# A change to a kernel

A Trainium2 kernel in raw Bass for eight cores. Each change is traced through the code before it is run; then its result is given, and at the end why.

## The inputs

From the reference program:

~~~python
D_MODEL = 1024
BATCH = 8
SEQ = 2048
DEPTH = 2
GRID_W = 64
CTX_LEN = 256
HEAD_DIM = 64
D_MIX = D_MODEL
A_WIDTH = D_MIX // 4
B_WIDTH = 3 * D_MIX // 8
C_WIDTH = D_MIX - A_WIDTH - B_WIDTH
A_BLOCKS = A_WIDTH // HEAD_DIM
B_HEADS = B_WIDTH // HEAD_DIM
C_HEADS = C_WIDTH // HEAD_DIM
CONV_W = 4
CONV_PAD_LEFT = 2
LRU_C = 8.0
GLA_RANK = 16
GLA_TAU = 16.0
CHUNK = 64
D_FF = 4 * D_MODEL
POS_BASE = 10000.0
EPS = 1e-6
SPLIT_SIZES = [A_WIDTH] * 2 + [B_WIDTH] * 4 + [GLA_RANK] + [C_WIDTH] * 4 + [C_HEADS] * 4
D_IN = sum(SPLIT_SIZES)
def setup_inputs(seed: int = 0) -> dict:
    key = jax.random.key(seed)
    ks = jax.random.split(key, 24)
    def nrm(k, shape, s):
        return s * jax.random.normal(k, shape, jnp.float32)
    x = nrm(ks[0], (BATCH, SEQ, D_MODEL), 1.0)
    c = nrm(ks[1], (BATCH, D_MODEL), 1.0)
    ctx = nrm(ks[2], (BATCH, CTX_LEN, D_MODEL), 1.0)
    c_ctx = nrm(ks[3], (D_MODEL,), 1.0)
    ada_w = nrm(ks[4], (DEPTH, D_MODEL, 6 * D_MODEL), D_MODEL ** -0.5)
    ada_b = nrm(ks[5], (DEPTH, 6 * D_MODEL), 0.01)
    norm1_g = 1.0 + nrm(ks[6], (DEPTH, D_MODEL), 0.02)
    norm2_g = 1.0 + nrm(ks[7], (DEPTH, D_MODEL), 0.02)
    w_in = nrm(ks[8], (DEPTH, D_MODEL, D_IN), D_MODEL ** -0.5)
    conv_w = nrm(ks[9], (DEPTH, CONV_W, A_WIDTH), CONV_W ** -0.5)
    conv_b = nrm(ks[10], (DEPTH, A_WIDTH), 0.01)
    lru_gate_w = nrm(ks[11], (DEPTH, 2, 2, A_BLOCKS, HEAD_DIM, HEAD_DIM), HEAD_DIM ** -0.5)
    lru_gate_b = nrm(ks[12], (DEPTH, 2, 2, A_WIDTH), 0.01)
    p = jax.random.uniform(ks[13], (DEPTH, 2, A_WIDTH), jnp.float32, 0.9, 0.999)
    lru_lambda = jnp.log(p) - jnp.log1p(-p)
    gla_w2 = nrm(ks[14], (DEPTH, 2, GLA_RANK, B_WIDTH), GLA_RANK ** -0.5)
    gla_b2 = 2.0 + nrm(ks[15], (DEPTH, 2, B_WIDTH), 0.1)
    i_bias = nrm(ks[16], (DEPTH, 2, C_HEADS), 0.1)
    f_bias = jnp.linspace(3.0, 6.0, C_HEADS, dtype=jnp.float32) + nrm(ks[17], (DEPTH, 2, C_HEADS), 0.1)
    mlstm_gate_b = jnp.stack([i_bias, f_bias], axis=2)
    head_norm_g = 1.0 + nrm(ks[18], (DEPTH, D_MIX), 0.02)
    w_out = nrm(ks[19], (DEPTH, D_MIX, D_MODEL), D_MIX ** -0.5)
    mlp_w1 = nrm(ks[20], (DEPTH, D_MODEL, D_FF), D_MODEL ** -0.5)
    mlp_w2 = nrm(ks[21], (DEPTH, D_FF, D_MODEL), D_FF ** -0.5)
    final_g = 1.0 + nrm(ks[22], (D_MODEL,), 0.02)
    return {"x": x, "c": c, "ctx": ctx, "c_ctx": c_ctx, "ada_w": ada_w, "ada_b": ada_b,
            "norm1_g": norm1_g, "norm2_g": norm2_g, "w_in": w_in, "conv_w": conv_w, "conv_b": conv_b,
            "lru_gate_w": lru_gate_w, "lru_gate_b": lru_gate_b, "lru_lambda": lru_lambda,
            "gla_w2": gla_w2, "gla_b2": gla_b2, "mlstm_gate_b": mlstm_gate_b, "head_norm_g": head_norm_g,
            "w_out": w_out, "mlp_w1": mlp_w1, "mlp_w2": mlp_w2, "final_g": final_g}
~~~

## The kernel

This version passes the check below. Parts that the changes do not touch are left out, as marked.

~~~python
import math
import numpy as np
import concourse.bass as bass
import concourse.mybir as mybir
from concourse.bass_utils import run_bass_kernel_spmd
F32 = mybir.dt.float32
BF16 = mybir.dt.bfloat16
I32 = mybir.dt.int32
AF = mybir.ActivationFunctionType
ALU = mybir.AluOpType
D = 1024
TL = 2048
TC = 256
T = TL + TC
NCH = T // 128
DEPTH = 2
# ... lines 17 to 92 left out
class Sig:
# ... lines 94 to 98 left out
    def up(self, *key):
        self.n += 1
        self.counts[key] = self.n
        return self.sem, 1
    def landed(self, *key):
        self.n += 16
        self.counts[key] = self.n
        return self.sem, 16
    def at(self, *key):
        return self.sem, (self.counts[key] if self.strict else self.counts.get(key, 0))
class Slots:
    def __init__(self):
        self.by = {}
    def swap(self, slot, sig, *key):
        old = self.by.get(slot)
        self.by[slot] = (sig, key)
# ... lines 115 to 118 left out
CHUNKS = [(0, 256, 1)] + [(256 + 512 * i, 512, 0) for i in range(4)]
GROUPS = 8
ORDERS = [list(range(NCH)), [1, 0] + list(range(NCH - 1, 1, -1))]
PASSES = [[(0, 768, [(0, 256, 1), (256, 512, 0)])] + [(t, 768, [(t, 384, 0), (t + 384, 384, 0)]) for t in (768, 1536)],
          [(t, 768, [(t, 384, 0), (t + 384, 384, 0)]) for t in (256, 1024)] + [(1792, 512, [(1792, 512, 0)])]]
# ... lines 124 to 129 stand in the diff
    nc = bass.Bass('TRN2', target_bir_lowering=False)
    def din(name, shape):
        return nc.dram_tensor(name, list(shape), F32, kind='ExternalInput').ap()
    x_d = din('x', [TL, D]); ctx_d = din('ctx', [TC, D]); cc_d = din('cc', [128, 16])
    adaw_d = din('ada_w', [DEPTH, D, 6 * D]); win_d = din('w_in', [DEPTH, D, DIN])
    wg24_d = din('wg24', [DEPTH, D, 120]); sel_d = din('sel', [128, 12 * 128]); gatew_d = din('gatew', [DEPTH, 128, 8 * 128])
    w2_d = din('gla_w2', [DEPTH, 2, 16, 384]); wout_d = din('w_out', [DEPTH, D, D])
    w1_d = din('mlp_w1', [DEPTH, D, DFF]); wm2_d = din('mlp_w2', [DEPTH, DFF, D])
    prm_d = din('prm', [DEPTH, 128, NPRM]); fg_d = din('fg', [128, D]); cst_d = din('cst', [128, NCST])
# ... lines 139 to 143 left out
    at = [base]
    size = {F32: 4, BF16: 2, I32: 4}
    def tile(name, cols, dt=F32, off=None):
        if off is None:
            off = at[0]
            at[0] = off + (cols * size[dt] + 31) // 32 * 32
        assert off + cols * size[dt] <= nc.sbuf_usable_end, (name, off)
        return nc.alloc_sbuf_tensor_at(name, [128, cols], dt, offset=off)[:, :], off
    def v3(ap, b):
        return ap.rearrange('p (a b) -> p a b', b=b)
    def sig(name):
        return Sig(nc, name, counts, strict)
    IDf, _ = tile('IDf', 128)
    CB_, _ = tile('CB', 7 * 128, BF16); CB = v3(CB_, 128)
    IDb, MASKF, MASKB, ONESb, BLK64, EAb, EBb = [CB[:, i, :] for i in range(7)]
    MASKS = [MASKF, MASKB]
    PRM_, _ = tile('PRM', DEPTH * NPRM); PRM = v3(PRM_, NPRM)
    CCT, _ = tile('CCT', 16)
    CCb_, _ = tile('CCb', 16, BF16); CCb = v3(CCb_, 2)
    MOD_, _ = tile('MOD', DEPTH * 96); MOD = MOD_.rearrange('p (l a b) -> p l a b', l=DEPTH, b=2)
    A1_, _ = tile('A1', DEPTH * 16); A1 = A1_.rearrange('p (l a b) -> p l a b', l=DEPTH, b=2)
    A2_, _ = tile('A2', DEPTH * 16); A2 = A2_.rearrange('p (l a b) -> p l a b', l=DEPTH, b=2)
    EPSC, _ = tile('EPSC', 4)
    KAP_, _ = tile('KAP', DEPTH * 8); KAP = KAP_.rearrange('p (l a b) -> p l a b', l=DEPTH, b=2)
    NB_, _ = tile('NB', DEPTH * 18); NB = v3(NB_, 18)
    SS, _ = tile('SS', 4)
    SEL_, _ = tile('SEL', 12 * 128, BF16); SEL = v3(SEL_, 128)
    Wl_, _ = tile('Wl', 8 * 16, BF16); Wl = v3(Wl_, 16)
    W2_, _ = tile('W2', 768, BF16); W2 = W2_[0:16]
    BUF = [tile('BUF%d' % i, 8 * T, BF16) for i in range(2)]
    STREAM = [v3(b[0], T) for b in BUF]
    R = at[0]
    psum = nc.alloc_psum_tensor('psum', [128, 4096], F32)
    def ps(off, n, dt=F32, np_=128):
        if dt == F32:
            return psum[0:np_, off:off + n]
        return psum[0:np_, off:off + (n + 1) // 2].bitcast(dt)[:, 0:n]
    XP = psum[:, 256:256 + T]
    def prm(l, name, i=0):
        o, _ = PC[name]
        return PRM[:, l, o + i:o + i + 1]
    at[0] = R
    H2_, h2_off = tile('H2', 8 * 768, BF16); H2 = v3(H2_, 768)
    A1X, _ = tile('A1X', 8 * 768, BF16)
    RING = [tile('RING%d' % i, 4096, BF16)[0] for i in range(NR)]
    XT1_, _ = tile('XT1', 8 * 768)
    TM = [tile('TM%d' % i, 512)[0] for i in range(2)]
    TN = [tile('TN%d' % i, 512)[0] for i in range(2)]
    RS, _ = tile('RS', 768)
    XT0_, _ = tile('XT0', 8 * 768)
    XT = [v3(XT0_, 768), v3(XT1_, 768)]
    MIXEND = at[0]
    WO_, wo_off = tile('WO', 8 * D, BF16); WO = v3(WO_, D)
    A1Y = [tile('A1Y%d' % i, 24 * 768, BF16, BUF[i][1])[0] for i in range(2)]
    LASTB = v3(tile('LASTB', 4 * T, F32, BUF[(DEPTH - 1 + 1) % 2][1])[0], T // 2)
# ... lines 199 to 204 left out
    at[0] = h2_off
    Wx = [v3(tile('Wx%d' % i, 1024, BF16)[0], 128) for i in range(2)]
    Wga = [v3(tile('Wga%d' % i, 1024, BF16)[0], 128) for i in range(2)]
# ... lines 208 to 214 stand in the diff
        t, off = tile('XC%d' % a, T); XC.append(t)
        Ha.append(tile('Ha%d' % a, T, F32, off)[0])
        t, off = tile('XCb%d' % a, T, BF16); XCb.append(t)
        SQA.append(tile('SQA%d' % a, T, BF16, off)[0])
    RA = [tile('RA%d' % d, T)[0] for d in range(2)]
    IM = [tile('IM%d' % d, T)[0] for d in range(2)]
    E2 = [tile('E2%d' % i, 512)[0] for i in range(2)]
# ... lines 222 to 227 stand in the diff
    VA_, _ = tile('VA', T, BF16); VA = v3(VA_, 128)
    VB_, _ = tile('VB', T, BF16); VB = v3(VB_, 128)
    OUT, _ = tile('OUT', T); PL, _ = tile('PL', T)
    QDs = [tile('QD%d' % i, T, BF16)[0] for i in range(2)]
    KDs = [tile('KD%d' % i, T, BF16)[0] for i in range(2)]
    KTs = [v3(tile('KT0', T, BF16, qb_off)[0], 128), v3(tile('KT1', T, BF16, kb_off)[0], 128)]
    DECs = [tile('DEC%d' % i, NCH)[0] for i in range(2)]
# ... lines 235 to 243 left out
    at[0] = R + 12544
    XL_, _ = tile('XL', 8 * T); XL = v3(XL_, T)
    RSs = [tile('RSs%d' % i, 512)[0] for i in range(2)]
    TMPs = [tile('TMP%d' % i, 512)[0] for i in range(3)]
    CST, _ = tile('CST', NCST)
    PIDX = CST[:, 896:897]; RIDX = CST[:, 897:929]; CIDX = CST[:, 929:993]
    POSR_, _ = tile('POSR', 4 * 32); POSR = v3(POSR_, 32)
    POSC_, _ = tile('POSC', 4 * 64); POSC = v3(POSC_, 64)
    FRQ, _ = tile('FRQ', 2)
    PTI, _ = tile('PTI', 64, I32); PTF, _ = tile('PTF', 64); PTA = [tile('PTA%d' % i, 64)[0] for i in range(8)]
    assert at[0] <= wo_off + 4096
    at[0] = wo_off + 4096
# ... lines 256 to 263 stand in the diff
    d_aw = [sig('d_aw%d' % i) for i in range(3)]
    d_sel = sig('d_sel'); d_w2g = sig('d_w2g'); d_wl = sig('d_wl'); d_w24 = sig('d_w24'); d_gw = sig('d_gw')
    d_wx = [sig('d_wx%d' % i) for i in range(2)]; d_wga = [sig('d_wga%d' % i) for i in range(2)]
    d_wb = {(i, n): sig('d_wb%d%s' % (i, n)) for i in range(2) for n in 'qkvg'}
    d_wo = sig('d_wo'); d_bg = [sig('d_bg%d' % i) for i in range(DEPTH)]; d_ring = [sig('d_ring%d' % i) for i in range(NR)]
    d_out = [sig('d_out%d' % i) for i in range(2)]
    pe_x = sig('pe_x'); pe_ada = sig('pe_ada'); pe_norm = sig('pe_norm'); pe_lr = sig('pe_lr')
    pe_ga = sig('pe_ga'); pe_gp = sig('pe_gp'); pe_mlp = sig('pe_mlp'); pe_fin = sig('pe_fin')
    v_load = sig('v_load'); v_ada = sig('v_ada'); v_norm = sig('v_norm'); v_lr = sig('v_lr')
    v_ga = sig('v_ga'); v_gp = sig('v_gp'); v_mlp = sig('v_mlp'); v_fin = sig('v_fin')
# ... lines 274 to 279 stand in the diff
        return a_ga if g < 2 else a_gp
    def grp_pe(g):
        return pe_ga if g < 2 else pe_gp
    def kind_of(g):
# ... lines 284 to 291 left out
    def sync_program(e):
        e.dma_start(out=CST, in_=cst_d).then_inc(*d_cst.landed())
        for l in range(DEPTH):
            e.dma_start(out=PRM[:, l, :], in_=prm_d[l]).then_inc(*d_prm.landed(l))
        e.dma_start(out=CCT, in_=cc_d).then_inc(*d_cc.landed())
        for it in range(NCH):
            if it >= 3:
                e.wait_ge(*pe_x.at(it - 3, 1))
            src = ctx_d[it * 128:(it + 1) * 128, :] if it < 2 else x_d[(it - 2) * 128:(it - 1) * 128, :]
            e.dma_start(out=ST[it % 3], in_=src).then_inc(*d_st[it % 3].landed(it))
        for c, (t0, n, _) in enumerate(CHUNKS):
# ... lines 303 to 323 left out
    def tensor_program(e):
        banks = Slots()
        def take(b, *freed):
            free(e, banks.swap(b, *freed))
        def chain(out, pairs):
            for i, (lhsT, rhs) in enumerate(pairs):
                inst = e.matmul(out, lhsT=lhsT, rhs=rhs, start=(i == 0), stop=(i == len(pairs) - 1))
            return inst
        e.wait_ge(*d_cst.at())
        e.wait_ge(*v_load.at('cb'))
        for it in range(NCH):
            e.wait_ge(*d_st[it % 3].at(it))
            for half in range(2):
                b = (it * 2 + half) % 4
                take(b, v_load, 'x', it, half)
                for q in range(4):
                    k = half * 4 + q
                    inst = e.transpose(ps(b * 512 + q * 128, 128), ST[it % 3][:, k * 128:(k + 1) * 128], IDf)
# ... lines 342 to 353 left out
        def turn():
# ... lines 355 to 357 left out
            for q in range(4):
                inst = e.transpose(ps(7 * 512 + q * 2, 2), MR[j % 2][0:2, q * 128:(q + 1) * 128], IDf[0:2, 0:2])
# ... lines 360 to 366 left out
                chain(ps(c % 4 * 512, n), [(BLK64, SQ[:, t0:t0 + n])]).then_inc(*pe.up('hn', l, g, c))
        ada(4)
        turn()
        for c, (t0, n, _) in enumerate(CHUNKS):
# ... lines 371 to 374 left out
        for l in range(DEPTH):
            HT = STREAM[l % 2]; Y = STREAM[(l + 1) % 2]
            def proj(W, M, c):
                t0, n, _ = CHUNKS[c]
                return [(W[:, k, 0:M], HT[:, k, t0:t0 + n]) for k in range(8)]
# ... lines 380 to 383 left out
                chain(ps(c % 4 * 512, n, np_=16), proj(Wl, 16, c)).then_inc(*pe_lr.up('lr', l, c))
# ... lines 385 to 400 left out
            def lru_gates(a, blocks):
                for c, (t0, n, _) in enumerate(CHUNKS):
                    e.wait_ge(*g_ga.at('xcb', l, a, c))
                    for d in range(2):
                        for w in range(2):
                            b = d * 2 + w
                            take(b, a_ga, 'sr' if w == 0 else 'si', l, a, c, d)
                            chain(ps(b * 512, n), [(GW[:, a * 4 + d * 2 + w, :], XCb[a][:, t0:t0 + n])]).then_inc(*pe_ga.up('r' if w == 0 else 'i', l, a, c, d))
# ... lines 409 to 418 left out
            if l == 0:
                ada(5)
            lru_gates(1, [0, 0, 0, 0, 0])
            if l == 0:
# ... lines 423 to 429 stand in the diff
                    b = u[0] % 4
                    u[0] += 1
                    take(b, *freed)
                    return b * 512
                wb = WB[g % 2]
                e.wait_ge(*d_wb[g % 2, 'q'].at(l, g))
                for c, (t0, n, _) in enumerate(CHUNKS):
                    b = nxt(a_gp, 'q', l, g, c)
                    chain(ps(b, n), proj(wb['q'], 128, c)).then_inc(*pe_gp.up('q', l, g, c))
                e.wait_ge(*d_wb[g % 2, 'k'].at(l, g))
                for c, (t0, n, _) in enumerate(CHUNKS):
                    b = nxt(v_gp, 'k', l, g, c)
                    chain(ps(b, n), proj(wb['k'], 128, c)).then_inc(*pe_gp.up('k', l, g, c))
                e.wait_ge(*d_wb[g % 2, 'v'].at(l, g))
                for cb in range(0, NCH, 4):
                    b = nxt(v_gp, 'v1', l, g, cb)
                    for c in range(cb, min(cb + 4, NCH)):
                        inst = chain(ps(b + (c - cb) * 128, 128), [(HT[:, k, c * 128:(c + 1) * 128], wb['v'][:, k, :]) for k in range(8)])
                    inst.then_inc(*pe_gp.up('v', l, g, cb))
# ... lines 449 to 468 left out
                for d in range(2):
                    for cb in range(0, NCH, 4):
# ... lines 471 to 475 left out
                        for c in range(cb, min(cb + 4, NCH)):
                            inst = e.transpose(ps(b, 512, BF16)[:, (c - cb) * 128:(c - cb + 1) * 128], KDs[d][:, c * 128:(c + 1) * 128], IDb)
# ... lines 478 to 485 left out
                    e.matmul(ps(2560, 128), lhsT=KDs[d][64:128, t], rhs=QDs[d][64:128, t], start=True, stop=True).then_inc(*pe_gp.up('sc', l, g, d, i))
# ... lines 487 to 494 left out
                def outputs(d, i):
# ... lines 496 to 507 left out
                    s0, s1 = SCbs[d][:, i % 2, 0:128], SCbs[d][:, i % 2, 128:256]
                    inst = chain(ps(b * 512, 128), [(Sbs[d][:, i % 2, :], QDs[d][:, t]), (VA[:, c, :], s0), (VB[:, c, :], s1)])
                    if kd == 1:
                        if i > 0:
                            e.wait_ge(*g_gp.at('nsb', l, g, d, i - 1))
                        inst = chain(ps(b * 512 + 128, 128), [(nSbs[d][:, i % 2, :], QDs[d][:, t]), (EAb, s0), (EBb, s1)])
# ... lines 514 to 531 left out
            def sums2(p):
                for s, (t0, n, _) in enumerate(passes[p][2]):
# ... lines 534 to 536 left out
                    chain(ps(s * 512, n), [(ONESb, H2[:, k, o:o + n]) for k in range(8)]).then_inc(*pe_mlp.up('s2', l, p, s))
            def after(p, f):
                if l < DEPTH - 1:
                    if f == 9:
                        for s, (t0, n, _) in enumerate(passes[p][2]):
                            e.wait_ge(*a_mlp.at('sq1', l, p, s))
                            take(4 + s, a_mlp, 'ln1', l, p, s)
                            chain(ps((4 + s) * 512, n), [(ONESb, Y[:, k, t0:t0 + n]) for k in range(8)]).then_inc(*pe_mlp.up('s1', l, p, s))
                elif f % 5 == 2 and f // 5 < passes[p][1] // 128:
                    j = f // 5
                    if j == 0:
                        e.wait_ge(*v_mlp.at('x', l, p, 7, last_n(l, p)))
                    for half in range(2):
                        b = 4 + j % 2 * 2 + half
                        take(b, a_fin if half else a_fin, 'sq', p, j)
# ... lines 552 to 558 stand in the diff
            for p, (p0, pn, subs) in enumerate(passes):
                ns = len(subs)
                for f in range(32):
                    u = f // 4
# ... lines 563 to 565 left out
                    for s, (t0, n, _) in enumerate(subs):
# ... lines 567 to 570 left out
                        chain(ps(b * 512, n), [(v3(RING[i % NR], 512)[:, k, f % 4 * 128:f % 4 * 128 + 128], H2[:, k, t0 - p0:t0 - p0 + n]) for k in range(8)]).then_inc(*pe_mlp.up('w1', l, p, f, s))
                    if p > 0:
                        after(p - 1, f)
                for q in range(4):
                    for f in range(32):
# ... lines 576 to 579 left out
                        for kt in range(2):
                            for s, (t0, n, _) in enumerate(subs):
# ... lines 582 to 586 left out
                                inst = e.matmul(ps(b * 512, n), lhsT=v3(RING[i % NR], 256)[:, f % 16, kt * 128:(kt + 1) * 128], rhs=a1t(l, f, t0 - p0, n),
# ... lines 588 to 599 left out
    def vector_program(e):
        def tt(out, in0, in1, op):
            return e.tensor_tensor(out=out, in0=in0, in1=in1, op=op)
        def ts(out, in0, s1, s2, op0, op1=None):
# ... lines 604 to 606 left out
        def stt(out, in0, sc, in1, op0, op1):
            return e.scalar_tensor_tensor(out=out, in0=in0, scalar=sc, in1=in1, op0=op0, op1=op1)
        def scan(out, d0, d1, init):
            return e.tensor_tensor_scan(out=out, data0=d0, data1=d1, initial=init, op0=ALU.mult, op1=ALU.add)
# ... lines 611 to 671 left out
                e.tensor_copy(out=MR[j % 2][0:2, :], in_=ps(6 * 512, 512, np_=2)).then_inc(*v_ada.up('row', j))
# ... lines 673 to 703 left out
        for c, (t0, n, s_) in enumerate(CHUNKS):
# ... lines 705 to 714 left out
        for l in range(DEPTH):
            HT = STREAM[l % 2]; Y = STREAM[(l + 1) % 2]
# ... lines 717 to 726 left out
                e.tensor_copy(out=LRT[:, t0:t0 + n], in_=ps(c % 4 * 512, n, np_=16)).then_inc(*v_lr.up('lr', l, c))
# ... lines 728 to 734 left out
            def conv(a):
                o, _ = PC['convw']
                e.wait_ge(*a_ga.at('id', l, a, 4))
                for c, (t0, n, _) in enumerate(CHUNKS):
                    lo, hi = (0, TC) if c == 0 else (TC, T)
# ... lines 740 to 745 left out
            def recur(a):
                for d in range(2):
# ... lines 748 to 754 left out
                    else:
                        scan(IM[1][:, 0:TC][:, ::-1], RA[1][:, 0:TC][:, ::-1], IM[1][:, 0:TC][:, ::-1], 0.0).then_inc(*v_ga.up('scanc', l, a))
                        e.wait_ge(*v_ga.at('scanc', l, a))
                        scan(IM[1][:, TC:T][:, ::-1], RA[1][:, TC:T][:, ::-1], IM[1][:, TC:T][:, ::-1], IM[1][:, 0:1]).then_inc(*v_ga.up('scan', l, a, 1))
                e.wait_ge(*v_ga.at('scan', l, a, 1))
                tt(Ha[a], IM[0], IM[1], ALU.add).then_inc(*v_ga.up('h', l, a))
# ... lines 761 to 770 left out
            head_norm(l, 0, Ha[0], Y, RSA)
            recur(1)
            head_norm(l, 1, Ha[1], Y, RSA)
            if l == 0:
                e.wait_ge(*v_ada.at('mod', 2 * NADA - 1))
# ... lines 776 to 782 stand in the diff
                    b = u[0] % 4
                    u[0] += 1
                    return b * 512
                for c, (t0, n, _) in enumerate(CHUNKS):
                    e.wait_ge(*pe_gp.at('k', l, g, c))
# ... lines 788 to 791 left out
                for cb in range(0, NCH, 4):
                    nb4 = min(4, NCH - cb)
                    e.wait_ge(*pe_gp.at('v', l, g, cb))
                    e.tensor_copy(out=V1[:, cb:cb + nb4, 0:128], in_=v3(ps(nxt(), nb4 * 128), 128)).then_inc(*v_gp.up('v1', l, g, cb))
                for d in range(2):
                    u[0] += 5
                    for c in range(NCH):
                        plc = PL[:, c * 128:(c + 1) * 128]
                        e.wait_ge(*a_gp.at('pl', l, g, d, 4))
# ... lines 801 to 826 left out
                    e.tensor_copy(out=KTs[1][:, cb:cb + nb4, :], in_=v3(ps(nxt(), nb4 * 128, BF16), 128)).then_inc(*v_gp.up('kt', l, g, cb))
                for d in range(2):
                    if kd == 1:
                        e.memset(nSbs[d], 0.0)
                    inst = e.memset(Sbs[d], 0.0)
# ... lines 832 to 861 left out
                def add(d, i):
# ... lines 863 to 958 left out
    def scalar_program(e):
        def act(out, in_, func, bias=None, scale=None):
            kw = {}
            if bias is not None:
                kw['bias'] = bias
            if scale is not None:
                kw['scale'] = scale
            return e.activation(out=out, in_=in_, func=func, **kw)
# ... lines 967 to 969 left out
        act(FRQ, FRQ, AF.Exp, scale=-math.log(10000.0) / 256.0).then_inc(*a_load.up('frq'))
# ... lines 971 to 993 left out
        for c, (t0, n, s_) in enumerate(CHUNKS):
            e.wait_ge(*v_load.at('x', (t0 + n) // 128 - 1, 1))
            for k in range(8):
                inst = act(STREAM[0][:, k, t0:t0 + n], XL[:, k, t0:t0 + n], AF.Square)
# ... lines 998 to 1001 left out
            rs = RSs[c % 2][:, 0:n]
            act(rs, ps(c % 4 * 512, n), AF.Ln, bias=EPSC[:, 0:1], scale=1.0 / D).then_inc(*a_norm.up('ln', 0, c))
# ... lines 1004 to 1010 left out
        for l in range(DEPTH):
            HT = STREAM[l % 2]; Y = STREAM[(l + 1) % 2]
# ... lines 1013 to 1019 left out
            def conv_middle(a):
                o, _ = PC['convw']
                for c, (t0, n, _) in enumerate(CHUNKS):
                    e.wait_ge(*pe_ga.at('x', l, a, c))
                    act(XC[a][:, t0:t0 + n], XP[:, t0:t0 + n], AF.Identity, bias=prm(l, 'convb', a),
                        scale=PRM[:, l, o + a * 4 + 2:o + a * 4 + 3]).then_inc(*a_ga.up('id', l, a, c))
# ... lines 1026 to 1040 left out
            def roots(a):
                def root(i):
# ... lines 1043 to 1048 left out
                    act(t, t, AF.Exp, scale=0.5).then_inc(*a_ga.up('rt', l, a, d, c))
                for i in range(10):
# ... lines 1051 to 1053 left out
                    act(RA[d][:, t0:t0 + n], RA[d][:, t0:t0 + n], AF.Exp, scale=KAP[:, l, a * 2 + d, 0:1]).then_inc(*a_ga.up('ab', l, a, d, c))
# ... lines 1055 to 1063 left out
            sigmoids(1)
            e.wait_ge(*v_ga.at('h', l, 0))
            e.wait_ge(*g_ga.at('im', l, 1, 4, 1))
            head_norm(l, 0, Ha[0], SQA[0], RSA)
# ... lines 1068 to 1074 stand in the diff
                def nxt():
# ... lines 1076 to 1082 stand in the diff
                u[0] += 10
                t1n = 0
                for d in range(2):
                    nb = NB[:, l, kd * 6 + (g - 2) % 3 * 2 + d:kd * 6 + (g - 2) % 3 * 2 + d + 1]
                    for c, (t0, n, _) in enumerate(CHUNKS):
                        t = T1s[(c + d) % 2][:, 0:n]
                        e.wait_ge(*pe_gp.at('f', l, g, d, c))
                        if c >= 2:
                            e.wait_ge(*a_gp.at('pl', l, g, d, c - 2))
                        elif d == 1:
                            e.wait_ge(*v_gp.at('kd', l, g, 0, 4))
                        act(t, ps(nxt(), n), AF.Exp, bias=nb, scale=-1.0).then_inc(*a_gp.up('sp', l, g, d, c))
                        e.wait_ge(*a_gp.at('sp', l, g, d, c))
                        if d == 1 and c == 0 and kd == 0:
                            e.wait_ge(*a_gp.at('ek', l, g, 0, 4))
                        act(PL[:, t0:t0 + n], t, AF.Ln, bias=EPSC[:, 1:2]).then_inc(*a_gp.up('pl', l, g, d, c))
                    e.wait_ge(*v_gp.at('sc', l, g, d, NCH - 1))
# ... lines 1100 to 1129 left out
                    act(KTs[0][:, cb:cb + nb4, :], v3(ps(nxt(), nb4 * 128, BF16), 128), AF.Copy).then_inc(*a_gp.up('kt', l, g, cb))
# ... lines 1131 to 1158 left out
            def squares(key, p, s, ks):
                t0, n, _ = passes[p][2][s]
                o = t0 - passes[p][0]
                for k in ks:
                    e.wait_ge(*v_mlp.at('xo' if key == '2' else 'x', l, p, k, s))
                    dst = H2[:, k, o:o + n] if key == '2' else Y[:, k, t0:t0 + n]
# ... lines 1165 to 1266 left out
    def gpsimd_program(e):
# ... lines 1268 to 1278 left out
        def group_weights(l, g):
            c0 = (512 if kind_of(g) == 0 else 2064) + (g - 2) % 3 * 128
            for i, n in enumerate('qkvg'):
                e.dma_start(out=WB[g % 2][n], in_=cols(win_d[l], c0 + 384 * i)).then_inc(*d_wb[g % 2, n].landed(l, g))
        def mlp_weights(l, us):
            for u in us:
                if u < 8:
                    e.dma_start(out=w1s_d[l, u], in_=cols(w1_d[l], u * 512, 512)).then_inc(*d_bg[l].landed(u))
                else:
                    q, h = (u - 8) // 2, (u - 8) % 2
                    e.dma_start(out=w2s_d[l, q, :, h * 16:(h + 1) * 16, :],
                                in_=wm2_d[l][h * 2048:(h + 1) * 2048, q * 256:(q + 1) * 256].rearrange('(f p) c -> p f c', p=128)).then_inc(*d_bg[l].landed(u))
# ... lines 1291 to 1327 left out
        for l in range(DEPTH):
            if l > 0:
                e.wait_ge(*pe_gp.at('hn', l - 1, GROUPS - 1, 4))
# ... lines 1331 to 1343 left out
            if l == 0:
                ada(range(19, 24))
            lru_squares(l, 0)
            lru_inputs(l, 1)
# ... lines 1348 to 1366 stand in the diff
                        e.wait_ge(*pe_gp.at('po', l, g, d, i - 1))
                    else:
                        e.wait_ge(*v_gp.at('sbz', l, g))
                    e.tensor_tensor(out=Sbs[d][:, (i + 1) % 2, :], in0=SbFs[d][:, (i + 1) % 2, 0:128], in1=BLK64, op=ALU.mult).then_inc(*g_gp.up('sb', l, g, d, i))
                def nsb(d, i):
                    c = ORDERS[d][i]
                    e.wait_ge(*v_gp.at('r', l, g, d, i))
                    if i >= 1:
                        e.wait_ge(*pe_gp.at('po', l, g, d, i - 1))
                    else:
                        e.wait_ge(*v_gp.at('sbz', l, g))
                    e.tensor_scalar(out=nSbs[d][:, (i + 1) % 2, :], in0=BLK64, scalar1=Rsts[d][:, 128:129], scalar2=DECs[d][:, c:c + 1],
                                    op0=ALU.mult, op1=ALU.mult).then_inc(*g_gp.up('nsb', l, g, d, i))
                def add(d, i):
# ... lines 1381 to 1449 left out
~~~

## The check

Each version is built for the chip and then run in the instruction-level simulator with its race detector on. The run must end, and the outputs must be finite and agree with the reference within bounds. A version can fail by a data race, a semaphore race, a deadlock, NaN or inf, wrong values, a read of memory that it has not written, or a refusal by the build. The simulator fills memory that was never written with NaN and refuses most reads of bytes that still belong to an earlier tile.

## Change 1, to the kernel above

~~~diff
--- before.py
+++ after.py
@@ -124,6 +124,13 @@
 NADA = 12
 NU = 16
 NR = 3
+NF = 15
+LAG = 8
+RING_AT = [0, 1, 2, 7]
+def tiles_of(c):
+    return [0, 1] if c == 0 else list(range(4 * c - 2, 4 * c + 2))
+def slot_of(d, t):
+    return t if d == 0 else 1 - t if t < 2 else 19 - t
 def ada_l(j):
     return j // NADA, j % NADA
 def program(counts, strict):
@@ -208,7 +215,7 @@
     GW_, _ = tile('GW', 1024, BF16); GW = v3(GW_, 128)
     W24_, _ = tile('W24', 8 * 120, BF16); W24 = v3(W24_, 120)
     LRB, _ = tile('LRB', T, BF16); LRT = LRB[0:16]
-    WB = [{n: v3(tile('WB%d%s' % (i, n), 1024, BF16)[0], 128) for n in 'qkvg'} for i in range(2)]
+    WB = [{n: v3(tile('WB%d%s' % (i, n), 1024, BF16, wo_off + (i * 4 + j) * 2048)[0], 128) for j, n in enumerate('qkvg')} for i in range(2)]
     GRP = at[0]
     XC = []; XCb = []; Ha = []; SQA = []
     for a in range(2):
@@ -222,6 +229,27 @@
     TIo = [tile('TI%d' % i, 512) for i in range(2)]
     TI = [t[0] for t in TIo]; RSA = [tile('RSA%d' % i, 512, F32, TIo[i][1])[0] for i in range(2)]
     assert at[0] <= MIXEND
+    at[0] = GRP
+    NT = NCH - 1
+    GQD = [[tile('GQD%d%d' % (i, d), T, BF16)[0] for d in range(2)] for i in range(2)]
+    GKD = [[tile('GKD%d%d' % (i, d), T, BF16)[0] for d in range(2)] for i in range(2)]
+    GV = [v3(tile('GV%d' % i, T, BF16)[0], 128) for i in range(2)]
+    GU = [tile('GU%d' % d, 64 * NCH)[0] for d in range(2)]
+    GDF = [tile('GDF%d' % d, 64 * NCH)[0] for d in range(2)]
+    GPL = [tile('GPL%d' % d, 512)[0] for d in range(2)]
+    GEN = [[tile('GEN%d%d' % (i, d), 512, BF16)[0] for d in range(2)] for i in range(2)]
+    GEP = [[tile('GEP%d%d' % (i, d), 512, BF16)[0] for d in range(2)] for i in range(2)]
+    GKT = tile('GKT', 1024, BF16)[0].rearrange('p (d t f) -> p d t f', d=2, f=128)
+    GSC = [tile('GSC%d' % i, 512, BF16)[0] for i in range(3)]
+    GZ = [tile('GZ%d' % i, 512)[0] for i in range(2)]
+    GSQ, _ = tile('GSQ', 512, BF16)
+    GRS, _ = tile('GRS', 512)
+    RST, _ = tile('RST', 512, BF16)
+    assert at[0] <= MIXEND
+    at[0] = h2_off
+    GS = [[tile('GS%d%d' % (i, d), 64 * NCH, BF16)[0] for d in range(2)] for i in range(2)]
+    GDC = [[tile('GDC%d%d' % (i, d), NCH)[0] for d in range(2)] for i in range(2)]
+    assert at[0] <= h2_off + 12160
     at[0] = GRP
     Qb, qb_off = tile('Qb', T, BF16); Kb, kb_off = tile('Kb', T, BF16)
     V1_, _ = tile('V1', NCH * 130, BF16); V1 = v3(V1_, 130)
@@ -256,8 +284,8 @@
     ST = [tile('ST%d' % i, D)[0] for i in range(3)]
     at[0] = BUF[1][1] + 2 * T * 2
     AW = [v3(tile('AW%d' % i, 4096, BF16)[0], 512) for i in range(3)]
-    at[0] = BUF[1][1]
-    MR = [tile('MR%d' % i, 512, F32, wo_off + i * 2048)[0] for i in range(2)]
+    MROFF = [wo_off + 16384, BUF[1][1] + 33792]
+    MR = [tile('MR%d' % i, 512, F32, MROFF[i])[0] for i in range(2)]
     d_cst = sig('d_cst'); d_prm = sig('d_prm'); d_cc = sig('d_cc'); d_fg = sig('d_fg')
     d_st = [sig('d_st%d' % i) for i in range(3)]
     d_xs = sig('d_xs'); d_xt = [sig('d_xt%d' % i) for i in range(2)]; d_sp = [sig('d_sp%d' % i) for i in range(2)]
@@ -274,6 +302,8 @@
     a_load = sig('a_load'); a_ada = sig('a_ada'); a_norm = sig('a_norm'); a_lr = sig('a_lr')
     a_ga = sig('a_ga'); a_gp = sig('a_gp'); a_mlp = sig('a_mlp'); a_fin = sig('a_fin')
     g_ga = sig('g_ga'); g_gp = sig('g_gp')
+    pe_at = sig('pe_at'); v_at = sig('v_at'); a_at = sig('a_at'); g_at = sig('g_at')
+    bank = {}
     def grp_v(g):
         return v_ga if g < 2 else v_gp
     def grp_a(g):
@@ -423,7 +453,127 @@
                 ada(3, True)
             head_norm(l, 0, SQA[0])
             head_norm(l, 1, SQA[1])
-            for g in range(2, GROUPS):
+            rn = [0]
+            def item(key, *freed):
+                b = RING_AT[rn[0] % 4]
+                rn[0] += 1
+                take(b, *freed)
+                bank[key] = b * 512
+                return b * 512
+            def decays(n):
+                gi, c = divmod(n, 5)
+                t0, w, _ = CHUNKS[c]
+                if n == 0:
+                    e.wait_ge(*d_w2g.at(l))
+                    e.wait_ge(*v_lr.at('lr', l, 4))
+                for d in range(2):
+                    b = item(('f', l, n, d), a_at, 'sp', l, n, d)
+                    chain(ps(b, w), [(W2[:, d * 384 + gi * 128:d * 384 + (gi + 1) * 128], LRT[:, t0:t0 + w])]).then_inc(*pe_at.up('f', l, n, d))
+            def projected(m, n, freed):
+                gi, c = divmod(n, 5)
+                if c == 0:
+                    e.wait_ge(*d_wb[gi % 2, m].at(l, gi + 2))
+                b = item((m, l, n), *freed)
+                chain(ps(b, CHUNKS[c][1]), proj(WB[gi % 2][m], 128, c)).then_inc(*pe_at.up(m, l, n))
+            def values(n):
+                gi, c = divmod(n, 5)
+                if c == 0:
+                    e.wait_ge(*d_wb[gi % 2, 'v'].at(l, gi + 2))
+                b = item(('v', l, n), a_at, 'v', l, n)
+                for j, t in enumerate(tiles_of(c)):
+                    inst = chain(ps(b + j * 128, 128), [(HT[:, k, t * 128:(t + 1) * 128], WB[gi % 2]['v'][:, k, :]) for k in range(8)])
+                inst.then_inc(*pe_at.up('v', l, n))
+            def turned_keys(n):
+                gi, c = divmod(n, 5)
+                b = item(('kt', l, n), a_at, 'kt', l, n)
+                e.wait_ge(*v_at.at('kd', l, n))
+                for d in range(2):
+                    for j, t in enumerate(tiles_of(c)):
+                        inst = e.transpose(ps(b, 1024, BF16)[:, (d * 4 + j) * 128:(d * 4 + j + 1) * 128], GKD[gi % 2][d][:, t * 128:(t + 1) * 128], IDb)
+                inst.then_inc(*pe_at.up('kt', l, n))
+            def updates(n):
+                gi, c = divmod(n, 5)
+                ts_ = tiles_of(c)
+                b = item(('u', l, n), a_at, 'u', l, n)
+                e.wait_ge(*a_at.at('v', l, n))
+                e.wait_ge(*a_at.at('kt', l, n))
+                for d in range(2):
+                    for j, t in enumerate(ts_):
+                        o = (d * 4 + (j if d == 0 else len(ts_) - 1 - j)) * 64
+                        for h in range(2):
+                            hs = slice(h * 64, h * 64 + 64)
+                            inst = e.matmul(psum[hs, b + o:b + o + 64], lhsT=GKT[:, d, j, hs], rhs=GV[gi % 2][:, t, hs], start=True, stop=True)
+                inst.then_inc(*pe_at.up('u', l, n))
+            def scored(n, j):
+                gi, c = divmod(n, 5)
+                t = tiles_of(c)[j]
+                tok = slice(t * 128, (t + 1) * 128)
+                take(3 + j % 2, v_at, 'm', l, n, j)
+                for d in range(2):
+                    for h in range(2):
+                        hs = slice(h * 64, h * 64 + 64)
+                        inst = e.matmul(ps((3 + j % 2) * 512 + (d * 2 + h) * 128, 128), lhsT=GKD[gi % 2][d][hs, tok], rhs=GQD[gi % 2][d][hs, tok], start=True, stop=True)
+                inst.then_inc(*pe_at.up('sc', l, n, j))
+            def put_out(n, j):
+                gi, c = divmod(n, 5)
+                t = tiles_of(c)[j]
+                tok = slice(t * 128, (t + 1) * 128)
+                b = 5 + n % 2
+                if j == 0:
+                    take(b, v_at, 'z', l, n)
+                if c == 0 and j == 0:
+                    e.wait_ge(*v_at.at('s', l, gi, 1))
+                e.wait_ge(*v_at.at('m', l, n, j))
+                for h in range(2):
+                    hs = slice(h * 64, h * 64 + 64)
+                    pairs = []
+                    for d in range(2):
+                        sl = slot_of(d, t)
+                        if sl > 0:
+                            pairs.append((v3(GS[gi % 2][d], NCH)[hs, :, sl - 1], GQD[gi % 2][d][hs, tok]))
+                        pairs.append((GV[gi % 2][:, t, hs], GSC[j % 3][:, (d * 2 + h) * 128:(d * 2 + h + 1) * 128]))
+                    inst = chain(psum[hs, b * 512 + j * 128:b * 512 + (j + 1) * 128], pairs)
+                inst.then_inc(*pe_at.up('o', l, n, j))
+            def normed(n):
+                w = CHUNKS[n % 5][1]
+                b = item(('hn', l, n), a_at, 'ln', l, n)
+                e.wait_ge(*a_at.at('sq', l, n))
+                chain(ps(b, w), [(BLK64, GSQ[:, 0:w])]).then_inc(*pe_at.up('hn', l, n))
+            for n in range(NF + LAG + 1):
+                on = n - LAG
+                nt = len(tiles_of(on % 5)) if 0 <= on < NF else 0
+                if n < NF:
+                    decays(n)
+                if nt:
+                    scored(on, 0)
+                if 0 <= n - 1 < NF:
+                    projected('k', n - 1, (v_at, 'kd', l, n - 1))
+                if 0 <= on - 1 < NF:
+                    normed(on - 1)
+                if nt:
+                    scored(on, 1)
+                    put_out(on, 0)
+                if 0 <= n - 2 < NF:
+                    turned_keys(n - 2)
+                if 0 <= n - 1 < NF:
+                    projected('q', n - 1, (v_at, 'qd', l, n - 1))
+                if nt > 2:
+                    scored(on, 2)
+                if nt:
+                    put_out(on, 1)
+                if 0 <= n - 2 < NF:
+                    updates(n - 2)
+                if nt > 2:
+                    scored(on, 3)
+                    put_out(on, 2)
+                if nt > 2:
+                    put_out(on, 3)
+                if n % 5 == 1 and 0 <= n - 6 < NF:
+                    for m in range(n - 6, n - 1):
+                        projected('g', m, (a_at, 'g', l, m))
+                if 0 <= n - 1 < NF:
+                    values(n - 1)
+            for g in range(5, GROUPS):
                 kd = kind_of(g)
                 u = [0]
                 def nxt(*freed):
@@ -552,7 +702,7 @@
                         for q in range(4):
                             inst = e.transpose(ps(b * 512 + q * 128, 128), XT[p % 2][:, half * 4 + q, j * 128:(j + 1) * 128], IDf)
                         inst.then_inc(*pe_fin.up(p, j, half))
-            e.wait_ge(*d_wo.at(l))
+            e.wait_ge(*d_wo.at(l, 1))
             e.wait_ge(*grp_v(GROUPS - 1).at('y', l, GROUPS - 1, 4))
             out_proj(0, range(8))
             sums2(0)
@@ -776,7 +926,90 @@
                 scales(0, A2, 'n2g', 4)
                 scales(1, A1, 'n1g', 1)
                 scales(1, A2, 'n2g', 4)
-            for g in range(2, GROUPS):
+            e.wait_ge(*v_ga.at('y', l, 1, 4))
+            e.wait_ge(*pe_ga.at('hn', l, 1, 4))
+            e.memset(RST, 1.0).then_inc(*v_at.up('rst0', l))
+            e.wait_ge(*v_at.at('rst0', l))
+            e.memset(RST[:, 0:512:128], 0.0).then_inc(*v_at.up('rst', l))
+            for i in range(2):
+                for d in range(2):
+                    inst = e.memset(GDC[i][d][:, NT:NCH], 0.0)
+            inst.then_inc(*v_at.up('dz', l))
+            def running(n):
+                w = CHUNKS[n % 5][1]
+                for d in range(2):
+                    p = GPL[d][:, 0:w]
+                    if d == 1:
+                        p = p[:, ::-1]
+                    e.wait_ge(*a_at.at('pl', l, n, d))
+                    if n == 0:
+                        e.wait_ge(*v_at.at('rst', l))
+                    scan(p, RST[:, 0:w], p, 0.0).then_inc(*v_at.up('cs', l, n, d))
+            def keys(n):
+                gi, c = divmod(n, 5)
+                t0, w, _ = CHUNKS[c]
+                e.wait_ge(*pe_at.at('k', l, n))
+                if gi >= 2:
+                    e.wait_ge(*pe_at.at('o', l, n - 10, len(tiles_of(c)) - 1))
+                for d in range(2):
+                    e.wait_ge(*a_at.at('en', l, n, d))
+                    inst = tt(GKD[gi % 2][d][:, t0:t0 + w], ps(bank['k', l, n], w), GEN[n % 2][d][:, 0:w], ALU.mult)
+                inst.then_inc(*v_at.up('kd', l, n))
+            def queries(n):
+                gi, c = divmod(n, 5)
+                t0, w, _ = CHUNKS[c]
+                e.wait_ge(*pe_at.at('q', l, n))
+                for d in range(2):
+                    e.wait_ge(*a_at.at('ep', l, n, d))
+                    inst = stt(GQD[gi % 2][d][:, t0:t0 + w], ps(bank['q', l, n], w), 0.125, GEP[n % 2][d][:, 0:w], ALU.mult, ALU.mult)
+                inst.then_inc(*v_at.up('qd', l, n))
+            def masked(n, j):
+                e.wait_ge(*pe_at.at('sc', l, n, j))
+                i = j % 3
+                if j == 3:
+                    e.wait_ge(*pe_at.at('o', l, n, 0))
+                elif n > 0:
+                    e.wait_ge(*pe_at.at('o', l, n - 1, len(tiles_of((n - 1) % 5)) - 1))
+                tt(GSC[i].rearrange('p (d h t) -> p d h t', d=2, h=2), ps((3 + j % 2) * 512, 512).rearrange('p (d h t) -> p d h t', d=2, h=2),
+                   CB[:, 1:3, :].unsqueeze(2).broadcast_to([128, 2, 2, 128]), ALU.mult).then_inc(*v_at.up('m', l, n, j))
+            def states(gi):
+                for d in range(2):
+                    e.wait_ge(*a_at.at('u', l, 5 * gi + 4))
+                    e.wait_ge(*g_at.at('df', l, gi, d))
+                    if gi >= 2:
+                        e.wait_ge(*pe_at.at('o', l, 5 * gi - 6, 3))
+                    e.tensor_tensor_scan(out=GS[gi % 2][d], data0=GU[d], data1=GDF[d], initial=0.0, op0=ALU.add, op1=ALU.mult).then_inc(*v_at.up('s', l, gi, d))
+            def gated(n):
+                gi, c = divmod(n, 5)
+                t0, w, _ = CHUNKS[c]
+                e.wait_ge(*pe_at.at('o', l, n, len(tiles_of(c)) - 1))
+                e.wait_ge(*a_at.at('sq', l, n))
+                e.wait_ge(*a_at.at('g', l, n))
+                if n >= 2:
+                    e.wait_ge(*g_at.at('y', l, n - 2))
+                stt(GZ[n % 2][:, 0:w], ps((5 + n % 2) * 512, w), prm(l, 'hng', gi + 2), Y[:, gi + 2, t0:t0 + w], ALU.mult, ALU.mult).then_inc(*v_at.up('z', l, n))
+            for n in range(NF + LAG + 1):
+                on = n - LAG
+                nt = len(tiles_of(on % 5)) if 0 <= on < NF else 0
+                if nt:
+                    masked(on, 0)
+                    masked(on, 1)
+                if 0 <= on - 1 < NF:
+                    gated(on - 1)
+                if n < NF:
+                    running(n)
+                if 0 <= n - 1 < NF:
+                    keys(n - 1)
+                if nt > 2:
+                    masked(on, 2)
+                if 0 <= n - 1 < NF:
+                    queries(n - 1)
+                if nt > 2:
+                    masked(on, 3)
+                if n % 5 == 1 and 0 <= n - 6 < NF:
+                    states((n - 6) // 5)
+            e.wait_ge(*g_at.at('y', l, NF - 1))
+            for g in range(5, GROUPS):
                 kd = kind_of(g)
                 u = [5]
                 def nxt():
@@ -1068,7 +1301,110 @@
             roots(1)
             e.wait_ge(*v_ga.at('h', l, 1))
             head_norm(l, 1, Ha[1], SQA[1], RSA)
-            for g in range(2, GROUPS):
+            e.wait_ge(*v_ga.at('y', l, 1, 4))
+            def value_copy(n):
+                gi, c = divmod(n, 5)
+                ts_ = tiles_of(c)
+                e.wait_ge(*pe_at.at('v', l, n))
+                if gi >= 2:
+                    e.wait_ge(*pe_at.at('o', l, n - 10, len(ts_) - 1))
+                act(GV[gi % 2][:, ts_[0]:ts_[-1] + 1, :], v3(ps(bank['v', l, n], len(ts_) * 128), 128), AF.Copy).then_inc(*a_at.up('v', l, n))
+            def softplus(n):
+                gi, c = divmod(n, 5)
+                w = CHUNKS[c][1]
+                for d in range(2):
+                    p = GPL[d][:, 0:w]
+                    e.wait_ge(*pe_at.at('f', l, n, d))
+                    if n >= 1:
+                        e.wait_ge(*a_at.at('dc', l, n - 1))
+                    act(p, ps(bank['f', l, n, d], w), AF.Exp, bias=NB[:, l, gi * 2 + d:gi * 2 + d + 1], scale=-1.0).then_inc(*a_at.up('sp', l, n, d))
+                for d in range(2):
+                    p = GPL[d][:, 0:w]
+                    e.wait_ge(*a_at.at('sp', l, n, d))
+                    act(p, p, AF.Ln, bias=EPSC[:, 1:2]).then_inc(*a_at.up('pl', l, n, d))
+            def exponentials(n):
+                gi, c = divmod(n, 5)
+                w = CHUNKS[c][1]
+                ts_ = tiles_of(c)
+                for d in range(2):
+                    e.wait_ge(*v_at.at('cs', l, n, d))
+                    if n >= 2:
+                        e.wait_ge(*v_at.at('kd', l, n - 2))
+                    act(GEN[n % 2][d][:, 0:w], GPL[d][:, 0:w], AF.Exp, scale=1.0 / 16.0).then_inc(*a_at.up('en', l, n, d))
+                for d in range(2):
+                    if n >= 2:
+                        e.wait_ge(*v_at.at('qd', l, n - 2))
+                    act(GEP[n % 2][d][:, 0:w], GPL[d][:, 0:w], AF.Exp, scale=-1.0 / 16.0).then_inc(*a_at.up('ep', l, n, d))
+                for d in range(2):
+                    ends = v3(GPL[d][:, 0:w], 128)[:, :, 127 if d == 0 else 0]
+                    lo, hi = ts_[0], ts_[-1] + 1
+                    if d == 0:
+                        m = min(hi, NT)
+                        src, dst = ends[:, 0:m - lo], GDC[gi % 2][0][:, lo:m]
+                    else:
+                        s0, s1 = slot_of(1, hi - 1), min(slot_of(1, lo) + 1, NT)
+                        src, dst = ends[:, ::-1][:, 0:s1 - s0], GDC[gi % 2][1][:, s0:s1]
+                    if c == 0 and gi >= 2:
+                        e.wait_ge(*g_at.at('df', l, gi - 2, d))
+                    inst = act(dst, src, AF.Exp, scale=-1.0 / 16.0)
+                inst.then_inc(*a_at.up('dc', l, n))
+            def key_copy(n):
+                ts_ = tiles_of(n % 5)
+                e.wait_ge(*pe_at.at('kt', l, n))
+                if n >= 1:
+                    e.wait_ge(*pe_at.at('u', l, n - 1))
+                nt = len(ts_)
+                src = ps(bank['kt', l, n], 1024, BF16).rearrange('p (d t f) -> p d t f', d=2, f=128)
+                act(GKT[:, :, 0:nt, :], src[:, :, 0:nt, :], AF.Copy).then_inc(*a_at.up('kt', l, n))
+            def update_copy(n):
+                gi, c = divmod(n, 5)
+                ts_ = tiles_of(c)
+                nt = len(ts_)
+                e.wait_ge(*pe_at.at('u', l, n))
+                for d in range(2):
+                    s0 = min(slot_of(d, t) for t in ts_)
+                    if c == 0 and gi >= 1:
+                        e.wait_ge(*v_at.at('s', l, gi - 1, d))
+                    inst = act(v3(GU[d], NCH).rearrange('p f s -> p s f')[:, s0:s0 + nt, :], v3(ps(bank['u', l, n] + d * 256, nt * 64), 64), AF.Copy)
+                inst.then_inc(*a_at.up('u', l, n))
+            def squared(n):
+                w = CHUNKS[n % 5][1]
+                e.wait_ge(*pe_at.at('o', l, n, len(tiles_of(n % 5)) - 1))
+                if n >= 1:
+                    e.wait_ge(*pe_at.at('hn', l, n - 1))
+                act(GSQ[:, 0:w], ps((5 + n % 2) * 512, w), AF.Square).then_inc(*a_at.up('sq', l, n))
+            def factored(n):
+                w = CHUNKS[n % 5][1]
+                r = GRS[:, 0:w]
+                e.wait_ge(*pe_at.at('hn', l, n))
+                if n >= 1:
+                    e.wait_ge(*g_at.at('y', l, n - 1))
+                act(r, ps(bank['hn', l, n], w), AF.Ln, bias=EPSC[:, 0:1], scale=1.0 / 64).then_inc(*a_at.up('ln', l, n))
+                e.wait_ge(*a_at.at('ln', l, n))
+                act(r, r, AF.Exp, scale=-0.5).then_inc(*a_at.up('rs', l, n))
+            for n in range(NF + LAG + 1):
+                on = n - LAG
+                if 0 <= n - 2 < NF:
+                    value_copy(n - 2)
+                if n < NF:
+                    softplus(n)
+                if 0 <= on - 1 < NF:
+                    factored(on - 1)
+                if 0 <= n - 2 < NF:
+                    key_copy(n - 2)
+                if n < NF:
+                    exponentials(n)
+                if 0 <= n - 2 < NF:
+                    update_copy(n - 2)
+                if 0 <= on < NF:
+                    squared(on)
+                if n % 5 == 1 and 0 <= n - 6 < NF:
+                    for m in range(n - 6, n - 1):
+                        gi, c = divmod(m, 5)
+                        t0, w, _ = CHUNKS[c]
+                        e.wait_ge(*pe_at.at('g', l, m))
+                        act(Y[:, gi + 2, t0:t0 + w], ps(bank['g', l, m], w), AF.Silu).then_inc(*a_at.up('g', l, m))
+            for g in range(5, GROUPS):
                 kd = kind_of(g)
                 sc_ = 1.0 / 16.0 if kd == 0 else 1.0
                 u = [0]
@@ -1076,7 +1412,7 @@
                     b = u[0] % 4
                     u[0] += 1
                     return b * 512
-                e.wait_ge(*grp_v(g - 1).at('y', l, g - 1, 4))
+                e.wait_ge(*(g_at.at('y', l, NF - 1) if g == 5 else v_gp.at('y', l, g - 1, 4)))
                 for c, (t0, n, _) in enumerate(CHUNKS):
                     e.wait_ge(*pe_gp.at('q', l, g, c))
                     act(Qb[:, t0:t0 + n], ps(nxt(), n), AF.Copy, scale=0.125).then_inc(*a_gp.up('q', l, g, c))
@@ -1348,19 +1684,44 @@
             lru_squares(l, 1)
             if l == 0:
                 e.wait_ge(*v_ada.at('mod', 2 * NADA - 1))
-            e.dma_start(out=WO, in_=wout_d[l].rearrange('(g p) c -> p g c', p=128)).then_inc(*d_wo.landed(l))
             mlp_weights(l, range(4))
-            for g in range(2, GROUPS):
+            Y = STREAM[(l + 1) % 2]
+            for n in range(NF + LAG + 1):
+                on = n - LAG
+                if n % 5 == 0 and n < NF:
+                    mlp_weights(l, range(4 + n // 5 * 2, 6 + n // 5 * 2))
+                if 0 <= on - 1 < NF:
+                    gi, c = divmod(on - 1, 5)
+                    t0, w, _ = CHUNKS[c]
+                    e.wait_ge(*v_at.at('z', l, on - 1))
+                    e.wait_ge(*a_at.at('rs', l, on - 1))
+                    e.tensor_tensor(out=Y[:, gi + 2, t0:t0 + w], in0=GZ[(on - 1) % 2][:, 0:w], in1=GRS[:, 0:w], op=ALU.mult).then_inc(*g_at.up('y', l, on - 1))
+                if n % 5 == 0 and 0 <= n - 5 < NF:
+                    gi = (n - 5) // 5
+                    for d in range(2):
+                        e.wait_ge(*a_at.at('dc', l, n - 1))
+                        if gi == 0:
+                            e.wait_ge(*v_at.at('dz', l))
+                        else:
+                            e.wait_ge(*v_at.at('s', l, gi - 1, d))
+                        e.tensor_copy(out=v3(GDF[d], NCH), in_=GDC[gi % 2][d].unsqueeze(1).broadcast_to([128, 64, NCH])).then_inc(*g_at.up('df', l, gi, d))
+                if n % 5 == 1 and 0 <= n - 6 < NF:
+                    e.wait_ge(*pe_at.at('g', l, n - 2))
+                    group_weights(l, (n - 6) // 5 + 4)
+            for g in range(5, GROUPS):
                 kd = kind_of(g)
                 mlp_weights(l, range(2 * g, 2 * g + 2))
-                e.wait_ge(*grp_v(g - 1).at('y', l, g - 1, 4))
+                e.wait_ge(*(g_at.at('y', l, NF - 1) if g == 5 else v_gp.at('y', l, g - 1, 4)))
                 e.wait_ge(*v_gp.at('v1', l, g, 16))
                 e.tensor_copy(out=VA[:, :, 0:64], in_=V1[:, :, 0:64])
                 e.tensor_copy(out=VB[:, :, 64:128], in_=V1[:, :, 64:128]).then_inc(*g_gp.up('vb', l, g))
                 e.memset(OUT, 0.0).then_inc(*g_gp.up('oz', l, g))
+                e.wait_ge(*pe_gp.at('g', l, g, 4))
                 if g + 2 < GROUPS:
-                    e.wait_ge(*pe_gp.at('g', l, g, 4))
                     group_weights(l, g + 2)
+                else:
+                    half = slice((g % 2) * 4, (g % 2) * 4 + 4)
+                    e.dma_start(out=WO[:, half, :], in_=wout_d[l].rearrange('(g p) c -> p g c', p=128)[:, half, :]).then_inc(*d_wo.landed(l, g % 2))
                 def sb(d, i):
                     e.wait_ge(*a_gp.at('sbf', l, g, d, i))
                     if i >= 1:
~~~

### Trace

1. Hunks in order.
- Constants NF=15, LAG=8, ring banks [0,1,2,7], helpers `tiles_of` and `slot_of`.
- WB moves to `wo_off`, so GRP drops.
- New GLA tiles sit at GRP, and GS/GDC at `h2_off`.
- MR moves to `wo_off+16384` and `BUF[1]+33792`.
- New semaphores pe_at, v_at, a_at, g_at, and a dict `bank`.
- PE, DVE, ACT and GpSimd get a 24-trip pipeline for groups 2-4. The old loop starts at 5.
- WO is loaded in halves, and the reader waits on `(l, 1)`.

2. Space. Wx, Wga, GW, W24 and LRB take 4096+4096+2048+1920+4608 = 16768, so GRP is R+16768. The new tiles sum to:
- GQD 18432, GKD 18432, GV 9216, GU 9216, GDF 9216
- GPL, GEN and GEP 4096 each, GKT 2048, GSC 3072, GZ 4096
- GSQ 1024, GRS 2048, RST 1024

That is 90112, ending at R+106880. MIXEND is R+109568, which leaves 2688. GS and GDC take 9216+384 = 9600, under 12160. MR[0] reaches R+128000. `base` and NPRM are not printed, so that total cannot be formed.

3. WB, WO, MR and ST. WB[i] is `wo_off+8192i`, 8192 bytes. WO half 0 is exactly WB[0], and half 1 is WB[1]. At g=6 GpSimd waits for `pe_gp 'g'` of 6, whose weights are WB[0], then loads half 0; g=7 does the same with half 1. The two DMAs add 32 per layer and `d_wo.at(l, 1)` wants the full sum, so no partial count can satisfy it. AW ends at 9216+24576 = 33792, where MR[1] begins. ST ends at `wo_off+16384`, where MR[0] begins. The waits on the first WB loads are in left-out lines.

4. Does the new region race with the LRU tiles? ACT begins with `v_ga.at('y', l, 1, 4)`. DVE waits for that and for `pe_ga 'hn'`, so SQA and GW have been read by PE before GKD, GDC or RST are written. GPL lies on E2, and GEN on TI/RSA, whose last readers precede y. GpSimd writes GDF only after 'dc'. Closed by those waits.

5. Ring banks without hn: f0 f1 k kt q u v per trip.
- f0(n) replaces kt(n-3), copied in ACT trip n-1.
- f1(n) replaces q(n-2), and k(n-1) replaces u(n-3).
- kt(n-2) replaces v(n-2), freed first in ACT trip n.
- q(n-1) replaces f0(n), and u(n-2) replaces f1(n), both freed by softplus(n).
- v(n-1) replaces k(n-1), freed by keys(n-1) in DVE trip n.

With hn the trip has eight items: hn replaces v(n-2), u replaces k(n-1), v replaces hn. For u, DVE needs masked(on,0), masked(on,1), gated(on-1) and running(n) first, and PE has issued sc 0 and 1 by then. No cycle.

6. The gate burst at n=6: g0 to g4 replace k(5), kt(4), q(5), u(4), g0. ACT reaches silu g0 after `update_copy`, which waits for u(4), issued by PE before the burst. v(5) then replaces g1. GpSimd waits for g(4) and loads group 4 into WB[0]; PE needs it at n=11. k, q and v of group 2 were issued by trip 5, so their reads precede. Closed.

7. States. updates of n=5gi+4 are copied at trip 5gi+6, the same trip as `states(gi)`; df is issued at 5gi+5 after dc(5gi+4). put_out of on=5gi is at trip 5gi+8. update_copy of the next group waits for 's'. GS reuse at gi=2 waits for o(4,3). The last trip, n=23, gates and normalises on-1=14.

8. Slots. Backward tiles 1,0,17..2 map to 0,1,2..17. For c=1 `dc` fills s0=14 to 17 exclusive from tiles 5,4,3; c=4 forward fills 14 to 16. Column 17 is zeroed under 'dz', so the flat scan restarts for each feature. The scan computes (state+U)*decay, matching keys scaled by exp(+P/16) and queries by exp(-P/16). RST zeros at 0,128,256,384 restart the running sum in both directions. Nothing unwritten is read: GU gets all 18 slots.

9. Operands. `masked` takes one PSUM tensor and one SBUF tensor with three free dims, within the 3-D patterns. `gated` and `keys` take one PSUM tensor each. GpSimd reads only GZ, GRS and GDC in SBUF. GKT holds 2x4x128 elements; its source is 1024 bf16, one bank. Legal.

10. Output banks 5+n%2. `squared` waits for the last 'o', `gated` waits for 'o' and 'sq', and PE retakes the bank after 'z' of n-2. ACT and DVE reads are thus ordered. GSC[0] for j=3 waits for o(n,0); the rest wait for the previous item's last 'o'. Closed.

11. Scores: the two heads use row strips 0:64 and 64:128 and write different columns of one bank, 3 or 4, with no wait between. The old line puts head 1 at `ps(2560,128)`; the other head's line is left out. The Trainium skill's PSUM page says different row tiles may not write one bank at once and that this raises a collision on the chip. Whether the simulator reports two same-queue TensorE writes at distinct columns is not shown. Left open, as the main possible bank conflict.

12. Put_out mixes K=64 and K=128 in one accumulation, h on separate quadrants. `start` clears a bank by quadrant, and earlier 128-column groups there are already complete. Values hold. The old loop's fill of the other halves of VA and VB stands in left-out lines, and GQD[1][1] covers VA. If that fill sat under a first-group test it would not run; the printed lines do not show it.

13. Weighing. Bank reuse, waits, slot arithmetic and space close. The open places are the row strips of step 11, then the unprinted initialisation of step 12. No certain failure follows from printed lines. The riskiest new access is WO over WB, closed by `pe_gp.at('g', l, g, 4)`. The forecast is a pass, with a PSUM conflict as the main alternative.

Verdict before the run: it passes the check (chance of passing: 60 in 100).

### Result

The version failed with a data race.

~~~text
PsumBankConflict: PSUM bank conflict (core 0): PE WRITE(psum) and the earlier PE WRITE(psum) both use PSUM bank 3, partitions 0-31, and nothing orders them: the earlier instruction is PE instruction #1245 and engine PE is only synchronized with PE instructions through #1202. PSUM collision: two Tensor Engine matmuls from different row tiles (stationary operands at SBUF partitions 0 and 64, tiling mode 64x128) write the same PSUM bank quadrant (partitions 0-127 and 0-127) without ordering. The PE array runs different row tiles of one tiling mode concurrently; on trn2 this is NRT error 1004 (PSUM_COLLISION) at 4 or more fp32 columns per matmul and silently wrong sums at 1-2 columns.
Prior Instruction I-1799 :  PE Matmult out=[dt.float32@psum_set+1536:[[4096, 128], [1, 128]]] in=[dt.bfloat16@GQD00_109_set:[[2304, 64], [1, 128]], dt.bfloat16@GKD00_113_set:[[2304, 64], [1, 128]]] start_tensor_calc=True stop_tensor_calc=True tile_size=(64, 128) tile_position=(0, 0) 
Current Instruction I-1800 :  PE Matmult out=[dt.float32@psum_set+1664:[[4096, 128], [1, 128]]] in=[dt.bfloat16@GQD00_109_set+147456:[[2304, 64], [1, 128]], dt.bfloat16@GKD00_113_set+147456:[[2304, 64], [1, 128]]] start_tensor_calc=True stop_tensor_calc=True tile_size=(64, 128) tile_position=(64, 0) 
~~~

## Trying a fix

Step 11 found this: I-1799 and I-1800 are the two heads' score matmuls, row tiles (0, 0) and (64, 0), at columns 1536 and 1664 of bank 3. A repair must order the strips inside `scored`; a PE completion wait keeps banks 3 and 4 alternating.

~~~diff
--- before.py
+++ after.py
@@ -510,9 +510,11 @@
                 tok = slice(t * 128, (t + 1) * 128)
                 take(3 + j % 2, v_at, 'm', l, n, j)
-                for d in range(2):
-                    for h in range(2):
-                        hs = slice(h * 64, h * 64 + 64)
+                for h in range(2):
+                    hs = slice(h * 64, h * 64 + 64)
+                    if h == 1:
+                        e.wait_ge(*pe_at.at('s0', l, n, j))
+                    for d in range(2):
                         inst = e.matmul(ps((3 + j % 2) * 512 + (d * 2 + h) * 128, 128), lhsT=GKD[gi % 2][d][hs, tok], rhs=GQD[gi % 2][d][hs, tok], start=True, stop=True)
-                inst.then_inc(*pe_at.up('sc', l, n, j))
+                    inst.then_inc(*pe_at.up('sc' if h == 1 else 's0', l, n, j))
             def put_out(n, j):
                 gi, c = divmod(n, 5)
~~~

Both directions of head 0 complete before head 1 starts, so one bank never has two row tiles in flight. Reuse of banks 3 and 4 still waits for 'm', which follows 'sc'. Columns and space are unchanged. The new count 's0' is raised by PE before PE waits for it, so it adds no cycle. `put_out` keeps its strips on separate output quadrants. The main risk is a later fault in the pipeline or its handover that this stop hid. Chance of passing: 70 in 100.

The patched version passed the check.

The run confirms that the wait on 's0' orders the two head strips; the patched version was not run on a chip. The patch cures the fault and gives up the overlap of the heads inside `scored`. The try's "A repair must order the strips" is too strong: a separate bank for each head would also meet the rule. Its columns 1536 and 1664 count from the start of PSUM; within bank 3 they are columns 0 and 128. The `h`/`d` loop swap was not tested alone. The run reported no other fault.

## Why change 1 failed

The deciding rule is in the Trainium skill's PSUM page: different row tiles may not write one bank at the same time, and software must order them. Disjoint columns do not excuse the pair. What kept the heads apart before the change is not shown, since the first head's line is left out. The fault is real on the chip as well: the page measured error 1004 at four or more fp32 columns per matmul, and these write 128.

The trace in hindsight. Step 11 named the hazard and its rule, then left it open because the simulator's report for "two same-queue TensorE writes at distinct columns is not shown". That assumed queue order or distinct columns might excuse the pair. The cited page allows neither: it names TensorE against TensorE, asks software to synchronise, and counts by bank and quadrant. The absence of any wait between the two matmuls was printed, so step 13's "No certain failure follows" was false. So was its claim that the riskiest new access is WO over WB: the unordered pair in `scored` was the fault.

Step 12's reading of `put_out` holds: the heads write different partition halves, and the patched version passes with that addressing unchanged. The patch leaves the later-group code as it was too, so the pass shows no fault from the initialisation that step 12 left open.

To carry over. When matmuls contract over fewer than 128 partitions, check that no two of one tiling mode in different row tiles write the same PSUM bank and quadrant unless a wait or an explicit drain orders one after the other's completion; different columns or the shared TensorE queue do not order them.
